# A change to a kernel

A Trainium2 kernel in raw Bass. Each change is traced through the code before it is run; then its result is given, and at the end why.

## The inputs

From the reference program:

~~~python
D_MODEL = 1024
BATCH = 1
SEQ = 512
DEPTH = 1
ATTN_HEADS = 8
HEAD_DIM = 64
ATTN_WIDTH = ATTN_HEADS * HEAD_DIM
MOBA_BLOCK = 256
MOBA_TOPK = 3
MOBA_QCHUNK = 128
REL_BUCKETS = 32
REL_MAX_DISTANCE = 2048
GMLP_WIDTH = D_MODEL // 2
GMLP_GROUPS = 8
GMLP_GROUP_DIM = GMLP_WIDTH // GMLP_GROUPS
GMLP_CHUNK = 128
PEER_HEADS = 8
PEER_NKEYS = 128
PEER_EXPERTS = PEER_NKEYS * PEER_NKEYS
PEER_QDIM = 128
PEER_HALF = PEER_QDIM // 2
PEER_TOPK = 16
PEER_TOKCHUNK = 128
IN_WIDTH = 3 * ATTN_WIDTH + 2 * GMLP_WIDTH + 2 * D_MODEL
NORM_EPS = 1e-6
NEG_INF = -1e30
kernel_name = "hybrid_moba_gmlp_peer_block"
_drawn_inputs = setup_inputs
def setup_inputs(seed: int = 0) -> dict:
    key = jax.random.key(seed)
    ks = jax.random.split(key, 24)
    f32 = jnp.float32
    L = DEPTH
    def nrm(k, shape, scale):
        return jax.random.normal(k, shape, f32) * scale
    return {
        "x": nrm(ks[0], (BATCH, SEQ, D_MODEL), 1.0),
        "c": nrm(ks[1], (BATCH, D_MODEL), 1.0),
        "ada_w": nrm(ks[2], (L, D_MODEL, 6 * D_MODEL), 0.5 * D_MODEL ** -0.5),
        "ada_b": nrm(ks[3], (L, 6 * D_MODEL), 0.02),
        "pre_g1": 1.0 + nrm(ks[4], (L, D_MODEL), 0.02),
        "post_g1": 1.0 + nrm(ks[5], (L, D_MODEL), 0.02),
        "w_in": nrm(ks[6], (L, D_MODEL, IN_WIDTH), D_MODEL ** -0.5),
        "gmlp_ln_g": 1.0 + nrm(ks[7], (L, GMLP_WIDTH), 0.02),
        "gmlp_ln_b": nrm(ks[8], (L, GMLP_WIDTH), 0.02),
        "gmlp_w_s": nrm(ks[9], (L, GMLP_GROUPS, GMLP_CHUNK, GMLP_CHUNK), GMLP_CHUNK ** -0.5),
        "gmlp_b_s": 1.0 + nrm(ks[10], (L, GMLP_GROUPS, GMLP_CHUNK), 0.02),
        "rel_bias": nrm(ks[11], (REL_BUCKETS, ATTN_HEADS), 0.5),
        "w_branch_attn": nrm(ks[12], (L, ATTN_WIDTH, D_MODEL), ATTN_WIDTH ** -0.5),
        "w_branch_gmlp": nrm(ks[13], (L, GMLP_WIDTH, D_MODEL), GMLP_WIDTH ** -0.5),
        "w_out": nrm(ks[14], (L, D_MODEL, D_MODEL), D_MODEL ** -0.5),
        "pre_g2": 1.0 + nrm(ks[15], (L, D_MODEL), 0.02),
        "post_g2": 1.0 + nrm(ks[16], (L, D_MODEL), 0.02),
        "peer_w_query": nrm(ks[17], (L, D_MODEL, PEER_HEADS * PEER_QDIM), D_MODEL ** -0.5),
        "peer_sub_keys": nrm(ks[18], (L, 2, PEER_NKEYS, PEER_HALF), PEER_HALF ** -0.5),
        "peer_u": nrm(ks[19], (L, PEER_EXPERTS, D_MODEL), D_MODEL ** -0.5),
        "peer_v": nrm(ks[20], (L, PEER_EXPERTS, D_MODEL), D_MODEL ** -0.5),
    }
def setup_inputs(seed=0):
    import zlib
    import numpy as np
    out = dict(_drawn_inputs(seed))
    spreads = {}
    factors = {'gmlp_ln_g': 3.466, 'gmlp_ln_b': 3.648, 'gmlp_b_s': 2.87, 'post_g2': 8.0}
    for name, (base, spread) in spreads.items():
        noise = np.random.default_rng([zlib.crc32(name.encode()), seed]).standard_normal(out[name].shape)
        drawn = base * np.exp(spread * noise) if base else spread * noise
        out[name] = jnp.asarray(drawn.astype(out[name].dtype))
    for name, factor in factors.items():
        out[name] = (out[name] * factor).astype(out[name].dtype)
    return out
~~~

## The kernel

This version passes the check below. Parts that the changes do not touch are left out, as marked.

~~~python
from contextlib import ExitStack
import math
import numpy as np
import concourse.bass as bass
from concourse import mybir
P = 128
D = 1024
S = 512
NT = S // P
KD = D // P
HALF = 512
H, DH = 8, 64
AW = H * DH
GW = D // 2
G, GD = 8, 64
BUCKETS, MAX_DIST = 32, 2048
PH, NK, QD = 8, 128, 128
TOPK = 16
EPS = 1e-6
NEG = -1e30
LOWEST = -3.0e38
F32 = mybir.dt.float32
F32R = mybir.dt.float32r
U32 = mybir.dt.uint32
ALU = mybir.AluOpType
ACT = mybir.ActivationFunctionType
AX = mybir.AxisListType.X
N_ADA, N_IN = 6 * D // HALF, (3 * AW + 2 * GW + 2 * D) // HALF
ADA_FIRST = 4
BLOCKS = [("ada", b) for b in range(ADA_FIRST)]
for _b in range(N_IN):
    BLOCKS += [("in", _b)] + [("ada", b) for b in (ADA_FIRST + 2 * _b, ADA_FIRST + 2 * _b + 1) if b < N_ADA]
BLOCKS += [(kind, b) for kind in ("branch", "out") for b in range(2)]
BLOCK_NO = {block: n for n, block in enumerate(BLOCKS)}
N_BLK = len(BLOCKS)
RING = 3
GRP = 4
DT = NT - 1
DS = DT * P
STEP = 4
N_STEP = NK // STEP
CORNER = 4
CANDS = CORNER * TOPK + (TOPK - CORNER) * CORNER
EARLY = 20
POOL_ROWS = 2
def bucket_onehot():
    n = (S - 1) - np.arange(2 * S)
    exact = BUCKETS // 2
    nf = np.maximum(n, exact).astype(np.float32)
    large = exact + (np.log(nf / np.float32(exact)) / np.float32(math.log(MAX_DIST / exact))
                     * np.float32(BUCKETS - exact)).astype(np.int32)
    b = np.where(n < exact, n, np.minimum(large, BUCKETS - 1))
    hot = (np.arange(BUCKETS)[:, None] == b[None, :]) & (n >= 0)[None, :]
    return np.concatenate([hot, (n < 0)[None, :]]).astype(np.float32)
GATE_BLK = 5
def gate_jobs(a, b):
    return [("in", GATE_BLK + n // 4, n % 4) for n in range(a, b)]
def gates_before(h):
    at = 4 + 2 * h if h < 4 else 8 + h
    return gate_jobs(at, at + 1)
def gates_behind(h):
    return gate_jobs(5 + 2 * h, 6 + 2 * h) if h < 4 else []
JOBS = {}
# ... lines 64 to 85 left out
NORMS = [(0, t) for t in range(NT)] + [(1, 0), (1, 1), (2, 0), (2, 1), (1, 2), (1, 3), (2, 2), (2, 3)] \
    + [(3, t) for t in range(NT)]
NORM_NO = {norm: n + 1 for n, norm in enumerate(NORMS)}
def build(nc, x, c, ada_w, ada_b, rows_g, w_in, ln_gb, w_s, b_s, rel, w_branch, w_out, w_query, keys,
  u_exp, u_by_key, v_exp, hot, ident_in, anti_in, out):
    bias_dram = nc.dram_tensor("bias_scratch", [H, 2 * S], F32, kind="Internal").ap()
    ctx = ExitStack()
    with ctx:
        def sb(name, shape, dt=F32):
            return ctx.enter_context(nc.sbuf_tensor(name, shape, dt))
        def sem(name):
            return ctx.enter_context(nc.semaphore(name))
        base_byte = -(-nc.sbuf_base // 64) * 64
        def at(name, kb, shape, dt=F32):
            t = nc.alloc_sbuf_tensor_at(name, shape, dt, offset=base_byte + int(kb * 1024))
            return t[tuple(slice(None) for _ in shape)]
# ... lines 102 to 130 left out
        h2_0 = at("h2_0", 20, [P, D])
        pqT = at("pqT", 24, [P, PH, P])
        acc0 = at("acc0", 28, [P, D])
        skb = at("skb", 32, [P, 2 * NK])
        junk2 = at("junk2", 87.5, [P, D])
        picks = [at(f"picks{t}", kb, [P, 3, P]) for t, kb in enumerate((175.5, 99.5, 101, 177))]
        h2T = at("h2T", 119.5, [P, KD, S])
        wq = at("wq", 135.5, [P, 2, KD, HALF])
        cands = at("cands", 167.5, [P, PH, CANDS])
        top = at("top", 171, [P, 2 * PH, TOPK])
        top_i = at("top_i", 172, [P, 2 * PH, TOPK], U32)
        best = at("best", 173, [P, PH, TOPK])
        shifted = at("shifted", 173.5, [P, 2, P])
        match = at("match", 28, [P, 4 * TOPK, TOPK])
        starts = at("starts", 102.5, [P, P])
        expd = [at(f"expd{e}", kb, [P, P]) for e, kb in enumerate((91.5, 103, 108.5, 109))]
        h2 = at("h2", 175.5, [P, NT, D])
        scores = at("scores", 191.5, [P, 2, PH, 2 * NK])
        early, late = (at(f"lists{e}", kb, [P, 1280]) for e, kb in enumerate((92, 103.5)))
        def places_of(t):
            m = early if t < 2 else late
            return (m[:, 0:384].bitcast(U32).rearrange("p (n h k) -> p n h k", n=3, h=PH),
                    m[:, 384:768].rearrange("p (n h k) -> p n (h k)", n=3, h=PH),
                    m[:, 768:1024].rearrange("p (a s) -> p a s", a=2),
                    m[:, 1024:1280].rearrange("p (n k) -> p n k", n=2 * PH))
        iota_f = small[:, 224:240]
        esum, einv = small[:, 240:248], small[:, 248:256]
        split_at = 183.5
        h2_hi = at("h2_hi", split_at, [P, KD, DS], F32R)
        h2_lo = at("h2_lo", split_at + 12, [P, KD, DS], F32R)
        picksT = at("picksT", 178.5, [P, 3, DS])
        idx0 = at("idx0", 183, [P, P], U32)
        gate0 = picks[0][:, 2, :]
        apart = at("apart", 32, [P, 4, P])
        hot1 = [at(f"hot1_{r}", kb, [P, 4, P]) for r, kb in enumerate((163.5, 165.5, 167.5, 169.5))]
        hot2 = [at(f"hot2_{r}", kb, [P, 4, P]) for r, kb in enumerate((24, 26, 171.5, 32))]
        lane_i = at("lane_i", 174.5, [P, P], mybir.dt.int32)
        lane = at("lane", 175, [P, P])
# ... lines 169 to 187 left out
        def mod(row):
            return gate2[:, :] if row == 5 else mods5[:, row, :]
        def cols(a, n=1):
            return small[:, a:a + n]
# ... lines 192 to 204 left out
        def prob(h, i):
            at = [0, 128, 384, 768][i]
            return probs[:, h % 2, at:at + P * (i + 1)]
        banks = [ctx.enter_context(nc.psum_tensor(f"bank{i}", [P, HALF], F32)) for i in range(8)]
        bank_full = [sem(f"bank_full{i}") for i in range(8)]
        bank_free = [sem(f"bank_free{i}") for i in range(8)]
        def bank(*job):
            return banks[JOBS[job] % 8]
        def take(eng, *job):
            eng.wait_ge(bank_full[JOBS[job] % 8], JOBS[job] // 8 + 1)
            return bank(*job)
        def free(*job):
            return bank_free[JOBS[job] % 8]
        def last_of(jobs):
            return {n % 8: n // 8 + 1 for n in sorted(JOBS[job] for job in jobs)}
        def stored(eng, *jobs):
            for b, n in last_of(jobs).items():
                eng.wait_ge(bank_free[b], n)
        def multiplied(eng, *jobs):
            for b, n in last_of(jobs).items():
                eng.wait_ge(bank_full[b], n)
        def group(kind):
            return [j for j in JOBS if j[0] == kind]
# ... lines 228 to 233 left out
        cond_exp, cond_ready, sq_ready, rstd_ready, pool_const, pool_chain, dve_chain = (
            sem(n) for n in ("cond_exp", "cond_ready", "sq_ready", "rstd_ready", "pool_const", "pool_chain",
                             "dve_chain"))
# ... lines 237 to 240 left out
        wq_in, expd_ready, h2_hi_done, h2_lo_done, picks_ready, hot1_act, hot2_pool, hots_dve, apart_done = (
            sem(n) for n in ("wq_in", "expd_ready", "h2_hi_done", "h2_lo_done", "picks_ready", "hot1_act",
                             "hot2_pool", "hots_dve", "apart_done"))
        w_full, w_staged, picks_copied = sem("w_full"), sem("w_staged"), sem("picks_copied")
        picked, merge_read, own_gelu_done, y_taken = (
            sem(n) for n in ("picked", "merge_read", "own_gelu_done", "y_taken"))
        w_stored = [sem(f"w_stored{i}") for i in range(2)]
        u_raw_in, v_raw_in, w_row_in = ([sem(f"{n}{q}") for q in range(STEP)]
                                        for n in ("u_raw_in", "v_raw_in", "w_row_in"))
        u_hi_done, u_lo_done, v_hi_done, v_lo_done, a_full, gel_done, gated_done, g_hi_done, g_lo_done, v_done = (
            sem(n) for n in ("u_hi_done", "u_lo_done", "v_hi_done", "v_lo_done", "a_full", "gel_done",
                             "gated_done", "g_hi_done", "g_lo_done", "v_done"))
        idx_u_set, idx_v_set, u_rows_in, v_rows_in, u_rows_used, v_rows_used, coef_tick, acc_tick = (
            sem(n) for n in ("idx_u_set", "idx_v_set", "u_rows_in", "v_rows_in", "u_rows_used", "v_rows_used",
                             "coef_tick", "acc_tick"))
        chunks_summed, mods_ready = sem("chunks_summed"), sem("mods_ready")
        out_ready, out_stored = sem("out_ready"), sem("out_stored")
        dve_tick, pool_passed, scores_read = sem("dve_tick"), sem("pool_passed"), sem("scores_read")
        w_dram = nc.dram_tensor("w_scratch", [P, NK, DS], F32, kind="Internal").ap()
        DS_GROUPS = P // 4
        v_rows_by = v_exp.rearrange("(i b) d -> b i d", b=NK)
        def turn(j, q):
            return j // STEP + 1
        class Blocks:
            def __init__(self, array, axis):
                self.array, self.axis = array, axis
            def __getitem__(self, b):
                at_b = slice(b, b + 1) if isinstance(b, int) else bass.ds(b, 1)
                if self.axis == 0:
                    return self.array[at_b].rearrange("o p n -> (o p) n")
                return self.array[:, at_b].rearrange("p o n -> p (o n)")
        u_blocks, v_blocks, w_rows = Blocks(u_by_key, 0), Blocks(v_rows_by, 0), Blocks(w_dram, 1)
        def blk(n):
            return ring[:, n % RING]
        def landed(eng, *block):
            n = BLOCK_NO[block]
            eng.wait_ge(blk_in[n % RING], 16 * (n // RING + 1))
            return blk(n)
        sources = {"ada": ada_w, "in": w_in, "branch": w_branch, "out": w_out}
        w_src = [sources[kind][:, b * HALF:(b + 1) * HALF].rearrange("(k p) n -> p k n", p=P) for kind, b in BLOCKS]
        def last_reader(n):
            kind, b = BLOCKS[n]
            return {"ada": ("ada", b), "in": ("in", b, 3), "branch": ("bg", NT - 1, b), "out": ("y", NT - 1, b)}[kind]
# ... lines 284 to 313 left out
            def load_experts(q, b):
                sp.dma_start(u_raw[:, q].rearrange("p k e -> p (k e)"), u_blocks[b]).then_inc(u_raw_in[q], 16)
                sp.dma_start(v_raw[:, q], v_blocks[b]).then_inc(v_raw_in[q], 16)
            def load_gates(q, b):
                sp.dma_start(w_row[:, q], w_rows[b]).then_inc(w_row_in[q], 16)
            def store_gates(t, lo, hi, signal):
                sp.wait_ge(w_staged, DS_GROUPS * (t + 1))
                sp.dma_start(w_dram[:, lo:hi, t * P:(t + 1) * P], staged[t % 2][:, lo:hi]).then_inc(signal, 16)
# ... lines 322 to 332 left out
            def refill(n, q):
                b = n * STEP + q
                sp.wait_ge(u_lo_done, b + 1)
                sp.wait_ge(v_lo_done, b + 1)
                sp.wait_ge(gated_done, b + 1)
                load_experts(q, b + STEP)
                load_gates(q, b + STEP)
# ... lines 340 to 351 left out
        def _(pool):
            chain = [0]
            def link(ins):
                chain[0] += 1
                ins.then_inc(pool_chain, 1)
                pool.wait_ge(pool_chain, chain[0])
            def norm(k, t):
                pool.wait_ge(sq_ready, NORM_NO[k, t])
                link(pool.tensor_scalar(ms(k, t), sumsq(k, t), 1.0 / D, EPS, ALU.mult, ALU.add))
                pool.tensor_tensor(rstd(k, t), ms(k, t), mhalf, ALU.pow).then_inc(rstd_ready, 1)
# ... lines 362 to 371 left out
            pool.dma_start(ln_row, ln_gb.partition_broadcast(P)).then_inc(ln_in, 16)
            multiplied(pool, *group("ada"))
            pool.dma_start(wsT[:, :, :], w_s).then_inc(ws_in, 16)
            pool.wait_ge(ws_in, 16)
            pool.affine_select(out=wsT[:, :, :], in_=wsT[:, :, :], compare_op=ALU.is_ge, fill=0.0, base=0,
                               pattern=[[0, G], [1, P]], channel_multiplier=-1).then_inc(ws_masked, 1)
            for t in range(NT):
                pool.wait_ge(v_var, t + 1)
                link(pool.tensor_scalar(v_ms(t), mv(t)[:, 1:2], 1.0, EPS, ALU.mult, ALU.add))
                pool.tensor_tensor(v_rstd(t), v_ms(t), mhalf, ALU.pow).then_inc(v_rs, 1)
            multiplied(pool, *group("ba"))
            pool.dma_start(skb, keys).then_inc(keys_in, 16)
            for k, t in NORMS[NT:3 * NT]:
                norm(k, t)
            pool.memset(one, 1.0).then_inc(pool_const, 1)
            link(pool.iota(lane_i, pattern=[[1, P]], base=0, channel_multiplier=0))
            pool.tensor_copy(lane, lane_i).then_inc(pool_const, 1)
            def gather(table, rows, ix, signal):
                for s in range(GRP):
                    pool.indirect_dma_start(out=rows[:, s], out_offset=None, in_=table,
                                            in_offset=bass.IndirectOffsetOnAxis(ap=ix[:, s:s + 1], axis=0))\
                        .then_inc(signal, 16)
            def group_of(n):
                return idx0[:, n * GRP:(n + 1) * GRP] if isinstance(n, int) else idx0[:, bass.ds(n * GRP, GRP)]
            def gate_rows(n, g, r, token, some):
                slots = 2 if len(some) == 4 else 4
                if not isinstance(g, int) or g >= 2:
                    pool.wait_ge(w_full, g - (slots - 1))
                    pool.nop().then_inc(pool_passed, 1)
                if not isinstance(n, int) or n:
                    pool.wait_ge(hot2_pool, n)
                    pool.nop().then_inc(pool_passed, 1)
                four = slice(token, token + 4) if isinstance(token, int) else bass.ds(token, 4)
                pool.tensor_copy(four_picks, picksT[:, 1:3, four]).then_inc(picks_copied, 1)
                pool.wait_ge(picks_copied, n + 1)
                pool.nop().then_inc(pool_passed, 1)
                for j in some:
                    ins = pool.tensor_scalar(hot2[r][:, j], lane, four_picks[:, 0, j:j + 1], four_picks[:, 1, j:j + 1],
                                             ALU.is_equal, ALU.mult)
                ins.then_inc(hot2_pool, 1)
            pool.wait_ge(pool_const, 2)
            stored(pool, ("kT", 1))
            for g in range(2):
                gate_rows(g, g, g, 4 * g, range(4))
            with pool.Fori(1, EARLY // 2) as m:
                for r in range(2):
                    gate_rows(m * 2 + r, m * 2 + r, r, m * 8 + 4 * r, range(4))
            stored(pool, ("kT", 2), ("kT", 3))
            pool.wait_ge(hot1_act, EARLY)
            with pool.Fori(EARLY // 4, DT * DS_GROUPS // 4) as m:
                for e in range(2):
                    gate_rows(m * 2 + (EARLY // 2 + e), m * 4 + (2 * e + 1), 2 * e + 1, m * 16 + (8 * e + 4),
                              range(4 - POOL_ROWS, 4))
            multiplied(pool, *group("h2T"))
            pool.wait_ge(idx_ready, 1)
            pool.wait_ge(w_stored[0], 32)
            pool.wait_ge(w_stored[1], 32)
            pool.tensor_copy(idx_u, group_of(0)).then_inc(idx_u_set, 1)
            pool.wait_ge(idx_u_set, 1)
            gather(u_exp, u_rows, idx_u, u_rows_in)
# ... lines 432 to 452 left out
        def _(pe):
            def start(*job):
                if JOBS[job] >= 8:
                    pe.wait_ge(free(*job), JOBS[job] // 8)
                return bank(*job)
            def full(last, *job):
                last.then_inc(bank_full[JOBS[job] % 8], 1)
            def arrived(*block):
                return landed(pe, *block)
            def product(job, pairs):
                o = start(*job)
                for k, (a, b) in enumerate(pairs):
                    last = pe.matmul(o[:, :], a, b, start=(k == 0), stop=(k == len(pairs) - 1))
                full(last, *job)
            def transposes(job, blocks):
                o = start(*job)
                for k, a in enumerate(blocks):
                    last = pe.transpose(o[:, k * P:(k + 1) * P], a, ident[:, :])
                full(last, *job)
# ... lines 472 to 491 left out
            def project(*jobs):
                for _, b, j in jobs:
                    w = arrived("in", b)
                    cut = slice(j * P, (j + 1) * P)
                    product(("in", b, j), [(w[:, k, cut], hT[:, k, :]) if b < 2 else (hT[:, k, cut], w[:, k, :])
                                           for k in range(KD)])
            def logits(h):
                r0 = DH * (h % 2)
                for i in range(NT):
                    o = start("s", h, i)
                    w = P * (i + 1)
                    full(pe.matmul(o[:, 0:w], qT[r0:r0 + DH, h // 2, i * P:(i + 1) * P],
                                   kT[r0:r0 + DH, h // 2, 0:w], start=True, stop=True), "s", h, i)
# ... lines 505 to 554 left out
            def mixer_out(t):
                stored(pe, ("mT", t, 0), ("mT", t, 1))
                for f in range(2):
                    product(("y", t, f), [(mT[:, k, t * P:(t + 1) * P], wo[f][:, k, :]) for k in range(KD)])
# ... lines 559 to 575 left out
                    full(last, "pq", t, f)
                stored(pe, ("pq", t, 0), ("pq", t, 1))
                for q in range(4):
                    o = start("sc", t, q)
                    for e in range(2):
                        last = pe.matmul(o[:, e * 256:(e + 1) * 256], pqT[:, 2 * q + e, :], skb,
                                         start=True, stop=True)
                    full(last, "sc", t, q)
                if t + 2 < NT:
                    mixer_out(t + 2)
            def picks_across(t):
                pe.wait_ge(picks_ready, t + 1)
                transposes(("kT", t), [picks[t][:, a, :] for a in range(3)])
            picks_across(1)
            stored(pe, *[j for j in JOBS if JOBS[j] >= JOBS["kT", 1] - 7 and j not in (("kT", 2), ("kT", 3))])
            def spread(g, place, share):
                r = place % 2
                if share is None:
                    pe.wait_ge(hot1_act, g + 1)
                    pe.wait_ge(hot2_pool, g + 1)
                else:
                    pe.wait_ge(hots_dve, g - (EARLY - 1))
                    if r == 1:
                        pe.wait_ge(hot2_pool, share + 1)
                if isinstance(g, int):
                    if g >= 2:
                        pe.wait_ge(w_staged, g - 1)
                else:
                    pe.wait_ge(w_staged, g - 1)
                for j in range(4):
# ... lines 606 to 610 left out
            with pe.Fori(1, EARLY // 2) as m:
                for r in range(2):
                    spread(m * 2 + r, r, None)
            pe.wait_ge(w_staged, EARLY)
            picks_across(2)
            picks_across(3)
# ... lines 617 to 620 left out
            def first(j, r):
                pe.wait_ge(u_lo_done, j + 1)
                if not isinstance(j, int) or j >= 2:
                    pe.wait_ge(gel_done, j - 1)
                o = banks[6 + r][:, 0:DS]
                for k in range(KD):
                    pe.matmul(o, u_hi[:, r, k], h2_hi[:, k], start=(k == 0), stop=False)
                    pe.matmul(o, u_hi[:, r, k], h2_lo[:, k], start=False, stop=False)
                    last = pe.matmul(o, u_lo[:, r, k], h2_hi[:, k], start=False, stop=(k == KD - 1))
                last.then_inc(a_full, 1)
            def second(j, r):
                pe.wait_ge(v_lo_done, j + 1)
                pe.wait_ge(g_lo_done, j + 1)
                is_first, is_last = (isinstance(j, int) and j == n for n in (0, NK - 1))
                for t in range(DT):
                    cut = slice(t * P, (t + 1) * P)
                    for f in range(2):
                        o, half = banks[2 * t + f][:, :], slice(f * HALF, (f + 1) * HALF)
                        pe.matmul(o, g_hi[:, r, cut], v_hi[:, r, half], start=is_first, stop=False)
                        pe.matmul(o, g_hi[:, r, cut], v_lo[:, r, half], start=False, stop=False)
                        last = pe.matmul(o, g_lo[:, r, cut], v_hi[:, r, half], start=False, stop=is_last)
                last.then_inc(v_done, 1)
# ... lines 643 to 657 left out
        def _(act):
            def quads(a, t, f):
                return a[:, 4 * f:4 * f + 4, t * P:(t + 1) * P]
            def four(o):
                return o[:, :].rearrange("p (k t) -> p k t", k=4)
            def squares(k, t, a, spare):
                if NT * k + t:
                    act.wait_ge(sq_ready, NT * k + t)
                act.activation(spare, a, ACT.Square, accum_out=sumsq(k, t)).then_inc(sq_ready, 1)
# ... lines 667 to 674 left out
            for t in range(NT):
                for f in range(2):
                    o = take(act, "hT", t, f)
                    act.activation(quads(hT, t, f), four(o), ACT.Copy).then_inc(free("hT", t, f), 1)
            for h in range(H):
                o = take(act, "bt", h)
# ... lines 681 to 694 left out
            def gates(jobs):
                for _, b, j in jobs:
                    o = take(act, "in", b, j)
                    gate, f = (ga, b - 5) if b < 7 else (gg, b - 7)
                    act.activation(gate[:, j, f * HALF:(f + 1) * HALF], o[:, :], ACT.Tanh, scale=0.5)\
                        .then_inc(free("in", b, j), 1)
            def soft(h):
                for i in range(NT):
                    act.wait_ge(max_ready, NT * h + i + 1)
                    act.activation(prob(h, i), prob(h, i), ACT.Exp, bias=nmx(h, i), accum_out=rsum(h, i))\
                        .then_inc(exp_ready, 1)
# ... lines 706 to 709 left out
            for t in range(NT):
                o = take(act, "gT", t)
                act.activation(ygT[:, :, t * P:(t + 1) * P], four(o), ACT.Copy).then_inc(free("gT", t), 1)
            for h in range(H):
                if h + 1 < H:
# ... lines 715 to 728 left out
            for t in range(NT):
                for f in range(2):
                    if (t, f) == (0, 0):
                        multiplied(act, ("pv", H - 1))
                    o = take(act, "mT", t, f)
                    act.activation(quads(mT, t, f), four(o), ACT.Copy, scale=0.5).then_inc(free("mT", t, f), 1)
            def mixer_out(t):
                for f in range(2):
                    o = take(act, "y", t, f)
                    act.activation(nat[:, t, f * HALF:(f + 1) * HALF], o[:, :], ACT.Copy)\
                        .then_inc(free("y", t, f), 1)
                stored(act, ("y", t, 0), ("y", t, 1))
            sq = [NT]
            def squares_of(k, t, a, spare):
                act.wait_ge(sq_ready, sq[0])
                act.activation(spare, a, ACT.Square, accum_out=sumsq(k, t)).then_inc(sq_ready, 1)
                sq[0] += 1
            def gates_exp(t):
                act.wait_ge(picked, t + 1)
                act.activation(expd[t], shifted[:, t % 2], ACT.Exp).then_inc(expd_ready, 1)
            def x_squares(t):
                act.wait_ge(x_new, t + 1)
                squares_of(2, t, xr[:, t, :], junk2)
# ... lines 752 to 759 left out
            for t in range(NT):
                for f in range(2):
                    o = take(act, "h2T", t, f)
                    act.activation(quads(h2T, t, f), four(o), ACT.Copy).then_inc(free("h2T", t, f), 1)
                if t:
                    multiplied(act, *[("sc", t - 1, q) for q in range(4)])
                for f in range(2):
                    o = take(act, "pq", t, f)
                    act.activation(pqT[:, 4 * f:4 * f + 4, :], four(o), ACT.Copy).then_inc(free("pq", t, f), 1)
                if t >= 2:
                    act.wait_ge(scores_read, t - 1)
# ... lines 771 to 783 left out
            def picks_across(t):
                o = take(act, "kT", t)
                act.activation(picksT[:, :, (t - 1) * P:t * P], o[:, 0:3 * P].rearrange("p (a t) -> p a t", a=3),
                               ACT.Copy).then_inc(free("kT", t), 1)
            def stage(g, r, t, at_token):
                act.wait_ge(w_full, g + 1)
                o = banks[6 + r][:, :].rearrange("p (t b) -> p b t", t=4)
                tokens = slice(at_token, at_token + 4) if isinstance(at_token, int) else bass.ds(at_token, 4)
                act.activation(staged[t % 2][:, :, tokens], o, ACT.Copy).then_inc(w_staged, 1)
            def stages(t, lo, hi):
                with act.Fori(lo, hi) as m:
                    for r in range(2):
                        stage(m * 2 + (t * DS_GROUPS + r), r, t, m * 8 + 4 * r)
            def first_hots(g, r, token):
                if not isinstance(g, int) or g >= 2:
                    act.wait_ge(w_full, g - 1)
                if not isinstance(g, int) or g >= 1:
                    act.wait_ge(hot1_act, g)
                for j in range(4):
                    at_t = slice(token + j, token + j + 1) if isinstance(token, int) else bass.ds(token + j, 1)
                    ins = act.activation(apart[:, j], lane, ACT.Abs, bias=picksT[:, 0, at_t], scale=-1.0)
                ins.then_inc(apart_done, 1)
                act.wait_ge(apart_done, g + 1)
                act.activation(hot1[r], apart, ACT.Relu, bias=one, scale=-1.0).then_inc(hot1_act, 1)
            def hots_and_stages(lo, hi):
                with act.Fori(lo, hi) as m:
                    for r in range(2):
                        stage(m * 2 + (r - 2), r, 0, m * 8 + (4 * r - 8))
                        first_hots(m * 2 + r, r, m * 8 + 4 * r)
# ... lines 813 to 837 left out
            def u_high(j, q):
                r = q % 2
                act.wait_ge(u_raw_in[q], 16 * turn(j, q))
                if not isinstance(j, int) or j >= 2:
                    act.wait_ge(a_full, j - 1)
                act.activation(u_hi[:, r], u_raw[:, q], ACT.Copy).then_inc(u_hi_done, 1)
            def v_high(j, q):
                r = q % 2
                act.wait_ge(v_raw_in[q], 16 * turn(j, q))
                if not isinstance(j, int) or j >= 2:
                    act.wait_ge(v_done, j - 1)
                act.activation(v_hi[:, r], v_raw[:, q], ACT.Copy).then_inc(v_hi_done, 1)
# ... lines 850 to 863 left out
            def own_gelu(n):
                act.wait_ge(u_rows_used, n + 1)
                act.activation(dots_gelu, dots, ACT.Gelu_apprx_tanh).then_inc(own_gelu_done, 1)
# ... lines 867 to 892 left out
        def _(dve):
            chain = [0]
            def link(ins):
                chain[0] += 1
                ins.then_inc(dve_chain, 1)
                dve.wait_ge(dve_chain, chain[0])
# ... lines 899 to 902 left out
            for k in range(KD):
                dve.tensor_copy(cond[:, k, :], scol[:, k:k + 1].to_broadcast([P, P])).then_inc(cond_ready, 1)
            dve.wait_ge(ada_b_in, 32)
            def plus_bias(b):
                o = take(dve, "ada", b)
                half = mod(b // 2)[:, (b % 2) * HALF:(b % 2 + 1) * HALF]
                dve.tensor_tensor(half, o[:, :], half, ALU.add).then_inc(free("ada", b), 1)
            def with_gain(row, gain, one):
                link(dve.scalar_tensor_tensor(mod(row), mod(row), one, gains[:, gain, :], ALU.add, ALU.mult))
# ... lines 912 to 917 left out
            for t in range(NT):
                dve.wait_ge(rstd_ready, t + 1)
                link(dve.scalar_tensor_tensor(nat[:, t, :], xr[:, t, :], rstd(0, t), mod(1),
                                              ALU.mult, ALU.mult))
                dve.tensor_tensor(nat[:, t, :], nat[:, t, :], mod(0), ALU.add).then_inc(h_ready, 1)
            for kind, b in BLOCKS[ADA_FIRST:BLOCK_NO["in", GATE_BLK]]:
                if kind == "ada":
# ... lines 925 to 946 left out
            for t in range(NT):
                dve.wait_ge(v_rs, t + 1)
                link(dve.tensor_scalar(zv[:, t, :], zv[:, t, :], mv(t)[:, 0:1], v_rstd(t), ALU.subtract, ALU.mult))
                link(dve.tensor_tensor(zv[:, t, :], zv[:, t, :], ln_row[:, 0, :], ALU.mult))
                dve.tensor_tensor(zv[:, t, :], zv[:, t, :], ln_row[:, 1, :], ALU.add).then_inc(v_normed, 1)
            dve.wait_ge(v_normed, NT)
            dve.wait_ge(bs_in, 16)
# ... lines 954 to 964 left out
            def biased(h):
                if h >= 2:
                    multiplied(dve, *[("pT", h - 2, i) for i in range(NT)])
                for i in range(NT):
                    o = take(dve, "s", h, i)
                    w = P * (i + 1)
                    link(dve.tensor_tensor_reduce(out=prob(h, i), in0=o[:, 0:w], in1=bias[:, h, S - w:S], scale=1.0,
                                                  scalar=LOWEST, op0=ALU.add, op1=ALU.max, accum_out=mx(h, i)))
                    dve.nop().then_inc(free("s", h, i), 1)
                    dve.tensor_scalar(nmx(h, i), mx(h, i), -1.0, None, ALU.mult).then_inc(max_ready, 1)
            def normed(h):
                for i in range(NT):
                    dve.wait_ge(exp_ready, NT * h + i + 1)
                    link(dve.reciprocal(rinv(h, i), rsum(h, i)))
                    dve.tensor_scalar(prob(h, i), prob(h, i), rinv(h, i), None, ALU.mult).then_inc(p_ready, 1)
            stored(dve, *group("bt"))
            biased(0)
# ... lines 982 to 986 left out
            for t in range(NT):
                for f in range(2):
# ... lines 989 to 995 left out
                    stored(dve, ("ba", t, f), ("bg", t, f))
                    dve.tensor_tensor(ga[:, t, cut], ga[:, t, cut], gg[:, t, cut], ALU.add).then_inc(merged, 1)
            dve.nop().then_inc(merge_read, 1)
            def x_step(t):
                dve.wait_ge(rstd_ready, NORM_NO[1, t])
                dve.wait_ge(x_in[t], 32)
                link(dve.scalar_tensor_tensor(nat[:, t, :], nat[:, t, :], rstd(1, t), mod(2), ALU.mult, ALU.mult))
                dve.tensor_tensor(xr[:, t, :], xr[:, t, :], nat[:, t, :], ALU.add).then_inc(x_new, 1)
            def h2_step(t):
                rows = h2_0 if t == 0 else h2[:, t]
                dve.wait_ge(rstd_ready, NORM_NO[2, t])
                link(dve.scalar_tensor_tensor(rows, xr[:, t, :], rstd(2, t), mod(4), ALU.mult, ALU.mult))
                dve.tensor_tensor(rows, rows, mod(3), ALU.add).then_inc(h2_ready, 1)
            ticks = [0]
            def tick(ins):
                ticks[0] += 1
                ins.then_inc(dve_tick, 1)
            def settled():
                dve.wait_ge(dve_tick, ticks[0])
            def pick(t):
# ... lines 1016 to 1070 left out
                tick(ins)
                settled()
                tick(dve.tensor_copy(place_n, place))
                settled()
                i_of, j_of = pair[:, 0], pair[:, 1]
                tick(dve.scalar_tensor_tensor(i_of, place_n[:, 2], -float(TOPK - CORNER), place_n[:, 1],
                                              ALU.add, ALU.max))
                settled()
                tick(dve.tensor_scalar(starts, i_of, float(CORNER), float(CORNER * (TOPK - CORNER)),
                                       ALU.mult, ALU.add))
                settled()
                tick(dve.scalar_tensor_tensor(starts, i_of, float(TOPK), starts, ALU.mult, ALU.min))
                settled()
                tick(dve.tensor_tensor(j_of, place_n[:, 0], starts, ALU.subtract))
                settled()
                for a in range(2):
                    for half in range(2):
                        heads = slice(4 * half, 4 * half + 4)
                        rows = slice(4 * TOPK * half, 4 * TOPK * half + 4 * TOPK)
                        wide = [P, 4 * TOPK, TOPK]
                        tick(dve.tensor_tensor(match, iota_f.unsqueeze(1).to_broadcast(wide),
                                               pair[:, a, rows].unsqueeze(2).to_broadcast(wide), ALU.is_equal))
                        settled()
                        four = match.rearrange("p (h s) j -> p h s j", h=4)
                        tick(dve.tensor_tensor(four, four,
                                               top_f.rearrange("p (h a) j -> p h a j", a=2)[:, heads, a]
                                               .unsqueeze(2).to_broadcast([P, 4, TOPK, TOPK]), ALU.mult))
                        settled()
                        tick(dve.tensor_reduce(picks[t][:, a, rows], match, AX, ALU.add))
                        settled()
            def divide(t):
                dve.wait_ge(expd_ready, t + 1)
                heads = expd[t].rearrange("p (h k) -> p h k", h=PH)
                tick(dve.tensor_reduce(esum, heads, AX, ALU.add))
                settled()
                tick(dve.reciprocal(einv, esum))
                settled()
                dve.tensor_tensor(picks[t][:, 2, :].rearrange("p (h k) -> p h k", h=PH), heads,
                                  einv.unsqueeze(2).to_broadcast([P, PH, TOPK]), ALU.mult).then_inc(picks_ready, 1)
            x_step(0)
            x_step(1)
            h2_step(0)
            h2_step(1)
            multiplied(dve, *group("mT"))
            dve.wait_ge(h2_ready, 2)
            tick(dve.tensor_copy(iota_f, iota_i))
            pick(0)
            divide(0)
            for t in range(2, NT):
                x_step(t)
                h2_step(t)
                pick(t - 1)
                if t == 2:
                    divide(1)
            pick(NT - 1)
            divide(2)
            dve.wait_ge(h2_hi_done, 1)
            dve.tensor_tensor(h2_lo, h2T[:, :, P:S], h2_hi.bitcast(F32), ALU.subtract).then_inc(h2_lo_done, 1)
            divide(3)
            link(dve.memset(acc0, 0.0))
            dve.wait_ge(picks_ready, NT)
            dve.scalar_tensor_tensor(idx0, picks[0][:, 0, :], float(NK), picks[0][:, 1, :], ALU.mult, ALU.add)\
                .then_inc(idx_ready, 1)
            stored(dve, ("kT", 2), ("kT", 3))
            dve.wait_ge(pool_const, 2)
            with dve.Fori(EARLY // 4, DT * DS_GROUPS // 4) as m:
                for r in range(4):
                    dve.wait_ge(w_full, m * 4 + (r - 3))
                    dve.tensor_tensor(hot1[r], lane.unsqueeze(1).to_broadcast([P, 4, P]),
                                      picksT[:, 0, bass.ds(m * 16 + 4 * r, 4)].unsqueeze(2).to_broadcast([P, 4, P]),
                                      ALU.is_equal)
                    for j in range(4 if r % 2 == 0 else 4 - POOL_ROWS):
                        token = bass.ds(m * 16 + (4 * r + j), 1)
                        ins = dve.tensor_scalar(hot2[r][:, j], lane, picksT[:, 1, token], picksT[:, 2, token],
                                                ALU.is_equal, ALU.mult)
                    ins.then_inc(hots_dve, 1)
            def u_low(j, q):
                r = q % 2
                dve.wait_ge(u_hi_done, j + 1)
                dve.tensor_tensor(u_lo[:, r], u_raw[:, q], u_hi[:, r].bitcast(F32), ALU.subtract)\
                    .then_inc(u_lo_done, 1)
            def v_low(j, q):
                r = q % 2
                dve.wait_ge(v_hi_done, j + 1)
                dve.tensor_tensor(v_lo[:, r], v_raw[:, q], v_hi[:, r].bitcast(F32), ALU.subtract)\
                    .then_inc(v_lo_done, 1)
            def block_step(b, q):
                r = q % 2
                dve.wait_ge(gel_done, b + 1)
                dve.wait_ge(w_row_in[q], 16 * turn(b, q))
                dve.tensor_tensor(gated[:, r], gel[:, r], w_row[:, q], ALU.mult).then_inc(gated_done, 1)
                if not isinstance(b, int) or b + 2 < NK:
                    u_low(b + 2, (q + 2) % STEP)
                dve.wait_ge(g_hi_done, b + 1)
                dve.tensor_tensor(g_lo[:, r], gated[:, r], g_hi[:, r].bitcast(F32), ALU.subtract)\
                    .then_inc(g_lo_done, 1)
                if not isinstance(b, int) or b + 1 < NK:
                    v_low(b + 1, (q + 1) % STEP)
            def own(n, q):
# ... lines 1170 to 1178 left out
                if q == 2:
                    dve.wait_ge(own_gelu_done, n + 1)
                    dve.wait_ge(v_rows_in, n * (16 * GRP) + 16 * GRP)
                    gates = gate0[:, n * GRP:(n + 1) * GRP] if isinstance(n, int) else gate0[:, bass.ds(n * GRP, GRP)]
                    dve.tensor_tensor(coef, dots_gelu, gates, ALU.mult).then_inc(coef_tick, 1)
                    dve.wait_ge(coef_tick, n + 1)
                for s in (2 * q - 4, 2 * q - 3):
# ... lines 1186 to 1206 left out
            for t in range(NT):
                rows = acc0 if t == 0 else y_out[:, t - 1]
                dve.wait_ge(rstd_ready, NORM_NO[3, t])
                link(dve.scalar_tensor_tensor(rows, rows, rstd(3, t), gate2, ALU.mult, ALU.mult))
                dve.tensor_tensor(rows, xr[:, t, :], rows, ALU.add).then_inc(out_ready, 1)
def kernel(x, c, ada_w, ada_b, pre_g1, post_g1, w_in, gmlp_ln_g, gmlp_ln_b, gmlp_w_s, gmlp_b_s, rel_bias,
           w_branch_attn, w_branch_gmlp, w_out, pre_g2, post_g2, peer_w_query, peer_sub_keys, peer_u, peer_v):
# ... lines 1214 to 1216 left out
    half = QD // 2
# ... lines 1218 to 1234 left out
    args = [nc.dram_tensor(k, list(v.shape), F32, kind="ExternalInput").ap() for k, v in arrays.items()]
    out = nc.dram_tensor("out", [1, S, D], F32, kind="ExternalOutput").ap()
# ... lines 1237 to 1239 left out
~~~

## The check

Each version is built for the chip and then run in the instruction-level simulator with its race detector on. The run must end, and the outputs must be finite and agree with the reference within bounds. A version can fail by a data race, a semaphore race, a deadlock, NaN or inf, wrong values, a read of memory that it has not written, or a refusal by the build. The simulator fills memory that was never written with NaN and refuses most reads of bytes that still belong to an earlier tile. The race detector takes semaphore waits and drains, with what follows from them, as order. Queue order serves between TensorE's matmuls and transposes, except in the row-tile case below; on another engine it does not order a compute instruction's write after an earlier compute instruction's read, whatever the distance. It also counts as data races, when nothing orders them, two engines on one PSUM bank and 32-partition quadrant, reads included; two matmuls from different row tiles of one tiling mode into one bank and quadrant; and two Pool instructions in which different Q7 cores both read or both write the same 16 partitions, the cores being counted from each operand's start partition. A wait on an engine's compute instruction covers its earlier compute instructions. Most reads of SBUF or PSUM bytes last written under another tensor's name are refused, padding included.

## Change 1, to the kernel above

~~~diff
--- before.py
+++ after.py
@@ -41,7 +41,7 @@
 N_STEP = NK // STEP
 CORNER = 4
 CANDS = CORNER * TOPK + (TOPK - CORNER) * CORNER
-EARLY = 20
+EARLY = 12
 POOL_ROWS = 2
 def bucket_onehot():
     n = (S - 1) - np.arange(2 * S)
@@ -141,18 +141,22 @@
         top_i = at("top_i", 172, [P, 2 * PH, TOPK], U32)
         best = at("best", 173, [P, PH, TOPK])
         shifted = at("shifted", 173.5, [P, 2, P])
-        match = at("match", 28, [P, 4 * TOPK, TOPK])
+        matchings = [at(f"match{n}", kb, [P, 4 * TOPK, TOPK]) for n, kb in enumerate((28, 35.5, 39.5, 110, 114))]
         starts = at("starts", 102.5, [P, P])
         expd = [at(f"expd{e}", kb, [P, P]) for e, kb in enumerate((91.5, 103, 108.5, 109))]
         h2 = at("h2", 175.5, [P, NT, D])
         scores = at("scores", 191.5, [P, 2, PH, 2 * NK])
         early, late = (at(f"lists{e}", kb, [P, 1280]) for e, kb in enumerate((92, 103.5)))
+        names = [at(f"names{e}", kb, [P, 2 * PH * TOPK]) for e, kb in enumerate((97, 118))]
         def places_of(t):
             m = early if t < 2 else late
             return (m[:, 0:384].bitcast(U32).rearrange("p (n h k) -> p n h k", n=3, h=PH),
                     m[:, 384:768].rearrange("p (n h k) -> p n (h k)", n=3, h=PH),
                     m[:, 768:1024].rearrange("p (a s) -> p a s", a=2),
-                    m[:, 1024:1280].rearrange("p (n k) -> p n k", n=2 * PH))
+                    (m[:, 1024:1280] if t % 2 == 0 else names[t // 2]).rearrange("p (n k) -> p n k", n=2 * PH))
+        def match_of(t, c):
+            r = (4 * t + c) % 3
+            return matchings[r] if t < 2 or r == 0 else matchings[r + 2]
         iota_f = small[:, 224:240]
         esum, einv = small[:, 240:248], small[:, 248:256]
         split_at = 183.5
@@ -256,6 +260,7 @@
         chunks_summed, mods_ready = sem("chunks_summed"), sem("mods_ready")
         out_ready, out_stored = sem("out_ready"), sem("out_stored")
         dve_tick, pool_passed, scores_read = sem("dve_tick"), sem("pool_passed"), sem("scores_read")
+        matched, looked_up = sem("matched"), sem("looked_up")
         w_dram = nc.dram_tensor("w_scratch", [P, NK, DS], F32, kind="Internal").ap()
         DS_GROUPS = P // 4
         v_rows_by = v_exp.rearrange("(i b) d -> b i d", b=NK)
@@ -381,8 +386,25 @@
                 pool.tensor_tensor(v_rstd(t), v_ms(t), mhalf, ALU.pow).then_inc(v_rs, 1)
             multiplied(pool, *group("ba"))
             pool.dma_start(skb, keys).then_inc(keys_in, 16)
-            for k, t in NORMS[NT:3 * NT]:
+            def keys_of(t):
+                top_f = places_of(t)[3].rearrange("p (h a) j -> p h a j", a=2)
+                for c in range(4):
+                    heads = slice(4 * (c % 2), 4 * (c % 2) + 4)
+                    rows = slice(4 * TOPK * (c % 2), 4 * TOPK * (c % 2) + 4 * TOPK)
+                    m = match_of(t, c)
+                    four = m.rearrange("p (h s) j -> p h s j", h=4)
+                    pool.wait_ge(matched, 4 * t + c + 1)
+                    link(pool.tensor_tensor(four, four, top_f[:, heads, c // 2].unsqueeze(2)
+                                            .to_broadcast([P, 4, TOPK, TOPK]), ALU.mult))
+                    for w in (8, 4, 2):
+                        link(pool.tensor_tensor(m[:, :, 0:w], m[:, :, 0:w], m[:, :, w:2 * w], ALU.add))
+                    pool.tensor_tensor(picks[t][:, c // 2, rows], m[:, :, 0], m[:, :, 1], ALU.add)\
+                        .then_inc(looked_up, 1)
+            for k, t in NORMS[NT:3 * NT - 1]:
                 norm(k, t)
+            keys_of(0)
+            norm(*NORMS[3 * NT - 1])
+            keys_of(1)
             pool.memset(one, 1.0).then_inc(pool_const, 1)
             link(pool.iota(lane_i, pattern=[[1, P]], base=0, channel_multiplier=0))
             pool.tensor_copy(lane, lane_i).then_inc(pool_const, 1)
@@ -416,6 +438,8 @@
             with pool.Fori(1, EARLY // 2) as m:
                 for r in range(2):
                     gate_rows(m * 2 + r, m * 2 + r, r, m * 8 + 4 * r, range(4))
+            keys_of(2)
+            keys_of(3)
             stored(pool, ("kT", 2), ("kT", 3))
             pool.wait_ge(hot1_act, EARLY)
             with pool.Fori(EARLY // 4, DT * DS_GROUPS // 4) as m:
@@ -585,6 +609,7 @@
                     mixer_out(t + 2)
             def picks_across(t):
                 pe.wait_ge(picks_ready, t + 1)
+                pe.wait_ge(looked_up, 4 * t + 4)
                 transposes(("kT", t), [picks[t][:, a, :] for a in range(3)])
             picks_across(1)
             stored(pe, *[j for j in JOBS if JOBS[j] >= JOBS["kT", 1] - 7 and j not in (("kT", 2), ("kT", 3))])
@@ -1083,21 +1108,17 @@
                 settled()
                 tick(dve.tensor_tensor(j_of, place_n[:, 0], starts, ALU.subtract))
                 settled()
-                for a in range(2):
-                    for half in range(2):
-                        heads = slice(4 * half, 4 * half + 4)
-                        rows = slice(4 * TOPK * half, 4 * TOPK * half + 4 * TOPK)
-                        wide = [P, 4 * TOPK, TOPK]
-                        tick(dve.tensor_tensor(match, iota_f.unsqueeze(1).to_broadcast(wide),
-                                               pair[:, a, rows].unsqueeze(2).to_broadcast(wide), ALU.is_equal))
-                        settled()
-                        four = match.rearrange("p (h s) j -> p h s j", h=4)
-                        tick(dve.tensor_tensor(four, four,
-                                               top_f.rearrange("p (h a) j -> p h a j", a=2)[:, heads, a]
-                                               .unsqueeze(2).to_broadcast([P, 4, TOPK, TOPK]), ALU.mult))
-                        settled()
-                        tick(dve.tensor_reduce(picks[t][:, a, rows], match, AX, ALU.add))
-                        settled()
+            def matches(t):
+                pair = places_of(t)[2]
+                wide = [P, 4 * TOPK, TOPK]
+                for c in range(4):
+                    n = 4 * t + c
+                    if n >= 3:
+                        dve.wait_ge(looked_up, n - 2)
+                    rows = slice(4 * TOPK * (c % 2), 4 * TOPK * (c % 2) + 4 * TOPK)
+                    dve.tensor_tensor(match_of(t, c), iota_f.unsqueeze(1).to_broadcast(wide),
+                                      pair[:, c // 2, rows].unsqueeze(2).to_broadcast(wide), ALU.is_equal)\
+                        .then_inc(matched, 1)
             def divide(t):
                 dve.wait_ge(expd_ready, t + 1)
                 heads = expd[t].rearrange("p (h k) -> p h k", h=PH)
@@ -1115,20 +1136,22 @@
             dve.wait_ge(h2_ready, 2)
             tick(dve.tensor_copy(iota_f, iota_i))
             pick(0)
-            divide(0)
             for t in range(2, NT):
                 x_step(t)
+                divide(t - 2)
                 h2_step(t)
+                matches(t - 2)
                 pick(t - 1)
-                if t == 2:
-                    divide(1)
+            matches(NT - 2)
             pick(NT - 1)
+            matches(NT - 1)
             divide(2)
             dve.wait_ge(h2_hi_done, 1)
             dve.tensor_tensor(h2_lo, h2T[:, :, P:S], h2_hi.bitcast(F32), ALU.subtract).then_inc(h2_lo_done, 1)
             divide(3)
+            dve.wait_ge(picks_ready, NT)
+            dve.wait_ge(looked_up, 4 * NT)
             link(dve.memset(acc0, 0.0))
-            dve.wait_ge(picks_ready, NT)
             dve.scalar_tensor_tensor(idx0, picks[0][:, 0, :], float(NK), picks[0][:, 1, :], ALU.mult, ALU.add)\
                 .then_inc(idx_ready, 1)
             stored(dve, ("kT", 2), ("kT", 3))
~~~

### Trace

1. The hunks in order.
 - `EARLY` goes from 20 to 12.
 - One `match` at 28 becomes five `matchings`, at 28, 35.5, 39.5, 110 and 114. `names` at 97 and 118 are added. `places_of` gives odd t its `top_f` in `names`. `match_of` picks slot (4t+c)%3.
 - Semaphores `matched` and `looked_up` are added.
 - Pool gains `keys_of`: a multiply, three halving adds, and a last add into `picks[t]`. keys_of(0) and (1) surround the last norm; (2) and (3) follow the early `gate_rows` loop.
 - PE `picks_across` also waits on `looked_up`.
 - DVE loses the multiply and reduce from `pick` and gains `matches`. `divide` and `matches` are reordered, and the `acc0` memset moves behind two waits.

2. `EARLY`. Do the loop indices still join? Pool runs groups 0 and 1, then `pool.Fori(1, 6)` runs 2 to 11, so `hot2_pool` reaches 12. The later loop starts at m=3 with n = m*2 + 6 + e = 12, 13, which joins. Its g = 4*3+1 = 13 at r=1 waits `w_full` 10. DVE at m=3, r=0 waits `w_full` 9 and makes group 12; `spread(12)` waits `hots_dve` 12-11 = 1. The last m=23 makes group 95, the end of 3*32. The counts agree. The act lines around `hots_and_stages` are left out.

3. Bytes. A match buffer is 64*16*4 = 4 KiB, so the five cover 28-32, 35.5-39.5, 39.5-43.5, 110-114 and 114-118. `names` is 1 KiB: 97-98 and 118-119. Neighbours: `early` 92-97, `picks1` from 99.5, `expd3` 109-109.5, `h2T` from 119.5, `skb` 32-33. No printed tensor that is live together with them overlaps. The owners in lines 102 to 130 are unseen.

4. Could mixer data still be read when matches(0) first writes 35.5? `h2_step(2)` precedes it and waits `NORM_NO[2, 2]` = 11. Pool gives norms in order, and number 10 is (1,3), which needs the squares of the last mixer rows. All `("y", ...)` products are therefore finished. `pick(1)` writes 97 later still, and 110 and 114 first come at n=10 and n=8. Mixer weights and mixer inputs are no danger at those points.

5. Slot reuse. n=0,1,2 use 28, 35.5, 39.5; n=3 reuses 28 and waits `looked_up` 1, which is chunk 0 done. n=7 uses slot 1 again and waits 5, meaning chunk 4 done. n=8 takes 114, n=9 takes 28, n=10 takes 110, n=11 takes 114 with a wait of 9, covering chunk 8. n=15 takes 28 and waits 13, covering chunk 12. Since `looked_up` sits on the final add and the earlier Pool ops are chained by `link`, each reuse is ordered.

6. Pool operands. `four` is [P,4,16,16] against `top_f` broadcast over the slots; three free dims. The adds take 8, 4, 2 columns with disjoint halves, and the last gives 64 values to `picks[t][:, c // 2, rows]`. All are SBUF fp32; the Trainium skill's PSUM page keeps Pool out of PSUM, and none is touched. Every operand starts at partition 0, so each core stays on its own lanes. Each dependent add follows a `link`. Only one term per row is non-zero, so the sum equals the old reduction exactly.

7. Does `pick(1)` overwrite something still being read? `place` and `pair` of t=0 are shared, and matches(0) reads `pair` on DVE before it. DVE queue order does not cover that write. Inside `pick`, though, `settled()` follows ticked instructions issued after matches(0), and a wait on them covers the earlier ones; `pair` is written after several such waits. Pool's late reader is `top_f` only: t=0 in `early[1024:1280]`, t=1 in `names[0]`, t=2 in `late`, t=3 in `names[1]`. Four separate places, and none is rewritten.

8. Read after write on DVE. matches(t) reads `i_of` and `j_of` of pick(t); `pick` ends with `settled()` after `j_of`. `iota_f` was ticked before pick(0). Pool's `top_f` read follows `matched`, which covers the earlier DVE writes.

9. `shifted` and `divide`. pick(2) rewrites `shifted[0]`; divide(0), now ahead of pick(1), has waited `expd_ready` 1. pick(3) rewrites `shifted[1]` after divide(1) waited 2. `esum` and `einv` reuse is separated by ticked waits inside `divide`. Slot 2 of `picks` (DVE) and slots 0 and 1 (Pool) are disjoint bytes.

10. Removed DVE ordering. `picks_ready` no longer implies slots 0 and 1, so `picks_across(1)` waits `looked_up` 8, t=2 waits 12, t=3 waits 16. `idx0` waits 16. `acc0` at 28-32 shares bytes with matchings[0], last used by chunk 15; the memset comes after `looked_up` 16. Act's staging follows `w_full`, which comes from PE after `looked_up` 8 for the early groups; by the same chain `matchings[1]`, `[2]` and `names[0]` are finished with wherever the staging lies. Groups from 12 on follow `picks_across(3)`, after 16.

11. Deadlock, first part. Pool stops in keys_of(0) before norm (2,3). DVE reaches matches(0) after h2_step(2), which needs only norm (2,2), already given. n=3 waits for chunk 0, which Pool can do. h2_step(3) then gets (2,3) after keys_of(0). divide(1) needs `picked` 2, formerly before x_step(3) and now after it; x_step(3) needs only norm (1,3). matches(1) and keys_of(1) alternate freely, and `pool_const` follows.

12. Deadlock, second part. matches(2) at n=11 waits `looked_up` 9, so DVE holds pick(3) until Pool leaves the early loop and does chunk 8. Pool's group 11 waits `w_full` 10, which takes PE's `spread` with `hot1_act` and `w_staged` from act. Does act need pick(3) first? `scores` for t=3 needs `scores_read` 2 from pick(1): met. PE's `stored` excludes kT 2 and 3. `gates_exp(3)` waits `picked` 4; were it issued before act's early groups, a cycle would close. Its place is in left-out lines and is not guessed at. In the printed lines `expd_ready` 3 and 4 serve only divide(2) and divide(3), both after pick(3), and PE asks for `w_staged` `EARLY` before `picks_across(2)`; nothing printed requires `gates_exp(3)` ahead of the early groups.

13. Semaphores. `matched` rises on DVE only, `looked_up` on Pool only; totals are 16 each and nothing clears them. `link` counts sit outside the hardware loops, so its Python count stays true.

14. Weighing. No fault appears in the printed lines. The riskiest new access is the memset of `acc0` over matchings[0], closed by `dve.wait_ge(looked_up, 4 * NT)`. What remains is unseen: the earlier owners of 35.5-43.5, 97-98 and 110-119, and the place of `gates_exp(3)`, where a deadlock would be the likeliest failure. The forecast is a pass.

Verdict before the run: it passes the check (chance of passing: 80 in 100).

### Result

The version passed the check. It also gave the right result on a Trainium2 chip.

## Why change 1 passed

A near version failed with a data race:

~~~text
RaceCondition: Single-core race (core 0)
READ(match0_93) without proper synchronization with prior op WRITE(acc0_79) which is DVE instruction #943, but this READ is only synchronized with DVE instructions through #935.
Prior Instruction I-5397 : DVE Memset out=[dt.float32@acc0_79_set:[[1024, 128], [1, 1024]]] mode=Const constant=0  update:S[dve_chain]++1
Current Instruction I-694 :  PL TensorTensor wait:S[matched]>=16 out=[dt.float32@match0_93_set:[[1024, 128], [1, 1024]]] in=[dt.float32@match0_93_set:[[1024, 128], [1, 1024]], dt.float32@names1_108_set+144:[[256, 128], [32, 4], [0, 16], [1, 16]]] op=AluOpType.mult  update:S[pool_chain]++1
~~~

From that version to this one:

~~~diff
--- before.py
+++ after.py
@@ -1150,7 +1150,7 @@
             dve.tensor_tensor(h2_lo, h2T[:, :, P:S], h2_hi.bitcast(F32), ALU.subtract).then_inc(h2_lo_done, 1)
             divide(3)
-            link(dve.memset(acc0, 0.0))
             dve.wait_ge(picks_ready, NT)
             dve.wait_ge(looked_up, 4 * NT)
+            link(dve.memset(acc0, 0.0))
             dve.scalar_tensor_tensor(idx0, picks[0][:, 0, :], float(NK), picks[0][:, 1, :], ALU.mult, ALU.add)\
                 .then_inc(idx_ready, 1)
~~~

The easiest place to break is shared memory. `acc0` sits at 28 KiB, and so does `matchings[0]`; each is 4 KiB. `match_of(3, 3)` has (4*3+3) % 3 = 0, so the last chunk lives in exactly those bytes.

Before the change DVE made, multiplied and reduced `match` itself, with `settled()` after each step, so the later `memset(acc0, 0.0)` came after every reader. Now Pool multiplies and adds, and DVE only knows that it wrote the mask. What keeps it right is `dve.wait_ge(looked_up, 4 * NT)` ahead of `link(dve.memset(acc0, 0.0))`. `looked_up` rises on the last add of each chunk, whose earlier Pool operations are chained by `link`, so 16 means chunk 15 is finished.

The near version has the memset ahead of that wait. Its message shows Pool's multiply on `match0`, behind `matched>=16`, reading offset 144 of `names1` (4*32+16: heads from 4, second key), which is chunk 15. It is ordered with DVE only through #935, while the memset is #943. The rule, from the check's statement and the message, is that the wait on `matched` covers DVE only up to its increment, so a later write needs an order of its own.

The trace in hindsight. The forecast was right. Step 10 decided it, and step 14 named the very access on which the near version failed, with the wait that closes it.

One false detail, in step 11: "x_step(3) needs only norm (1,3)". `x_step` also has `dve.wait_ge(x_in[t], 32)`; the outcome does not turn on it. The other numbers recount as written: slots 28, 114 and 110, waits 9 and 13, groups 12 to 95.

Step 12 left the place of `gates_exp(3)` open and took `scores_read` 2 as coming from pick(1), both in left-out lines; steps 3 and 7 leaned on left-out lines too. The pass settles these for this version: no deadlock and no clash at 35.5, 97, 110 or 114 KiB.

To carry over. When the reader of a scratch buffer moves to another engine, check each later write to any tensor placed over those bytes, and ask whether it waits for that reader's completion and not merely for the producer's own earlier work.
